# Rescheduling of loads and weight preparation in the chunk-MLP u/gate loop (weight quarters, `lnbc` rows, z staging, the `s4` sum)

A Trainium2 kernel in Tile, reviewed for correctness before it was run.

## The reference

~~~python
import math
import jax, jax.numpy as jnp
from jax import lax
import numpy as np
D_MODEL = 1024
BATCH = 1
SEQ = 1024
DEPTH = 2
DEC_BATCH = 8
DEC_SEQ = 8
PAST_LEN = 8192
PAGE_SIZE = 128
N_MIXERS = 2
N_GLA = (DEPTH + 1) // 2
N_CMLP = DEPTH // 2
GLA_HEADS = 4
GLA_DK = D_MODEL // 2 // GLA_HEADS
GLA_DV = D_MODEL // GLA_HEADS
GLA_KW = GLA_HEADS * GLA_DK
GLA_VW = GLA_HEADS * GLA_DV
GLA_GATE_RANK = 16
GLA_GATE_TAU = 16.0
GLA_CHUNK = 64
GLA_IN_WIDTH = 2 * GLA_KW + 2 * GLA_VW + GLA_GATE_RANK
CMLP_WIDTH = D_MODEL
CMLP_GROUPS = 4
CMLP_GROUP_DIM = CMLP_WIDTH // CMLP_GROUPS
CMLP_CHUNK = 128
EPS = 1e-6
kernel_name = "hybrid_gla_chunkmlp_decode_step"
def rmsnorm(x, g):
    xf = x.astype(jnp.float32)
    y = xf * lax.rsqrt(jnp.mean(xf * xf, axis=-1, keepdims=True) + EPS)
    return (y * g.astype(jnp.float32)).astype(x.dtype)
def layernorm(x, g, b):
    xf = x.astype(jnp.float32)
    mu = jnp.mean(xf, axis=-1, keepdims=True)
    var = jnp.mean(jnp.square(xf - mu), axis=-1, keepdims=True)
    y = (xf - mu) * lax.rsqrt(var + EPS)
    return (y * g.astype(jnp.float32) + b.astype(jnp.float32)).astype(x.dtype)
def gla_chunked(q, k, v, log_a, s0, chunk):
    b, t, h, dk = q.shape
    dv = v.shape[-1]
    n = t // chunk
    def to_chunks(z):
        return z.astype(jnp.float32).reshape(b, n, chunk, h, z.shape[-1]).transpose(1, 0, 3, 2, 4)
    qc, kc, vc, ac = to_chunks(q), to_chunks(k), to_chunks(v), to_chunks(log_a)
    causal = jnp.tril(jnp.ones((chunk, chunk), dtype=bool))
    def step(state, inp):
        qi, ki, vi, ai = inp
        cum = jnp.cumsum(ai, axis=2)
        diff = cum[:, :, :, None, :] - cum[:, :, None, :, :]
        decay = jnp.exp(jnp.where(causal[:, :, None], diff, -jnp.inf))
        scores = jnp.einsum('bhtd,bhsd,bhtsd->bhts', qi, ki, decay)
        o_intra = jnp.einsum('bhts,bhsv->bhtv', scores, vi)
        o_inter = jnp.einsum('bhtd,bhdv->bhtv', qi * jnp.exp(cum), state)
        last = cum[:, :, -1:, :]
        k_dec = ki * jnp.exp(last - cum)
        new_state = jnp.exp(last[:, :, 0, :])[..., None] * state + jnp.einsum('bhsd,bhsv->bhdv', k_dec, vi)
        return new_state, o_intra + o_inter
    s_final, o = lax.scan(step, s0.astype(jnp.float32), (qc, kc, vc, ac))
    o = o.transpose(1, 0, 3, 2, 4).reshape(b, t, h, dv)
    return o, s_final
def gla_mixer(h, s0, w_in, w_a_up, b_a_up, g_onorm, w_out):
    bsz, t, _ = h.shape
    proj = h @ w_in
    q, k, v, gate, a_low = jnp.split(
        proj, [GLA_KW, 2 * GLA_KW, 2 * GLA_KW + GLA_VW, 2 * GLA_KW + 2 * GLA_VW], axis=-1)
    q = q.reshape(bsz, t, GLA_HEADS, GLA_DK) * (GLA_DK ** -0.5)
    k = k.reshape(bsz, t, GLA_HEADS, GLA_DK)
    v = v.reshape(bsz, t, GLA_HEADS, GLA_DV)
    gate_logit = (a_low @ w_a_up + b_a_up).astype(jnp.float32)
    log_a = (jax.nn.log_sigmoid(gate_logit) / GLA_GATE_TAU).reshape(bsz, t, GLA_HEADS, GLA_DK)
    o, s_new = gla_chunked(q, k, v, log_a, s0, math.gcd(t, GLA_CHUNK))
    o = rmsnorm(o, g_onorm).astype(h.dtype)
    o = o.reshape(bsz, t, GLA_VW) * jax.nn.silu(gate)
    return o @ w_out, s_new
def cmlp_mixer(h, w_in, ln_g, ln_b, w_spatial, b_spatial, w_out):
    bsz, t, _ = h.shape
    u, v, gate = jnp.split(h @ w_in, 3, axis=-1)
    v = layernorm(v, ln_g, ln_b)
    c = min(t, CMLP_CHUNK)
    n = t // c
    mask = jnp.tril(jnp.ones((c, c), dtype=w_spatial.dtype))
    ws = w_spatial[:, :c, :c] * mask
    bs = b_spatial[:, :c]
    vg = v.reshape(bsz, n, c, CMLP_GROUPS, CMLP_GROUP_DIM)
    mixed = jnp.einsum('gts,bnsgd->bntgd', ws, vg) + bs.T[:, :, None]
    z = u * mixed.reshape(bsz, t, CMLP_WIDTH) * jax.nn.silu(gate)
    return z @ w_out, v
def trunk(x, gla_states, norm_g, gla_w_in, gla_w_a_up, gla_b_a_up, gla_g_onorm, gla_w_out,
          cmlp_w_in, cmlp_ln_g, cmlp_ln_b, cmlp_w_spatial, cmlp_b_spatial, cmlp_w_out, norm_final):
    new_gla, new_v = [], []
    for i in range(DEPTH):
        h = rmsnorm(x, norm_g[i])
        j = i // N_MIXERS
        if i % N_MIXERS == 0:
            y, s = gla_mixer(h, gla_states[j], gla_w_in[j], gla_w_a_up[j], gla_b_a_up[j],
                             gla_g_onorm[j], gla_w_out[j])
            new_gla.append(s)
        else:
            y, vrows = cmlp_mixer(h, cmlp_w_in[j], cmlp_ln_g[j], cmlp_ln_b[j], cmlp_w_spatial[j],
                                  cmlp_b_spatial[j], cmlp_w_out[j])
            new_v.append(vrows)
        x = x + y
    return rmsnorm(x, norm_final), jnp.stack(new_gla), jnp.stack(new_v)
def setup_inputs(seed: int = 0) -> dict:
    key = jax.random.key(seed)
    ks = jax.random.split(key, 20)
    f32 = jnp.float32
    nrm = lambda k, s, sc: jax.random.normal(k, s, f32) * sc
    return {
        "x_prompt": nrm(ks[0], (BATCH, SEQ, D_MODEL), 1.0),
        "x_sample": nrm(ks[1], (DEC_BATCH, DEC_SEQ, D_MODEL), 1.0),
        "state_gla": nrm(ks[2], (N_GLA, DEC_BATCH, GLA_HEADS, GLA_DK, GLA_DV), 0.5),
        "norm_g": 1.0 + nrm(ks[3], (DEPTH, D_MODEL), 0.02),
        "gla_w_in": nrm(ks[4], (N_GLA, D_MODEL, GLA_IN_WIDTH), D_MODEL ** -0.5),
        "gla_w_a_up": nrm(ks[5], (N_GLA, GLA_GATE_RANK, GLA_KW), GLA_GATE_RANK ** -0.5),
        "gla_b_a_up": nrm(ks[6], (N_GLA, GLA_KW), 0.1),
        "gla_g_onorm": 1.0 + nrm(ks[7], (N_GLA, GLA_DV), 0.02),
        "gla_w_out": nrm(ks[8], (N_GLA, GLA_VW, D_MODEL), GLA_VW ** -0.5),
        "cmlp_w_in": nrm(ks[9], (N_CMLP, D_MODEL, 3 * CMLP_WIDTH), D_MODEL ** -0.5),
        "cmlp_ln_g": 1.0 + nrm(ks[10], (N_CMLP, CMLP_WIDTH), 0.02),
        "cmlp_ln_b": nrm(ks[11], (N_CMLP, CMLP_WIDTH), 0.02),
        "cmlp_w_spatial": nrm(ks[12], (N_CMLP, CMLP_GROUPS, CMLP_CHUNK, CMLP_CHUNK), CMLP_CHUNK ** -0.5),
        "cmlp_b_spatial": 1.0 + nrm(ks[13], (N_CMLP, CMLP_GROUPS, CMLP_CHUNK), 0.02),
        "cmlp_w_out": nrm(ks[14], (N_CMLP, CMLP_WIDTH, D_MODEL), CMLP_WIDTH ** -0.5),
        "norm_final": 1.0 + nrm(ks[15], (D_MODEL,), 0.02),
    }
def reference(x_prompt, x_sample, state_gla, norm_g, gla_w_in, gla_w_a_up, gla_b_a_up, gla_g_onorm,
              gla_w_out, cmlp_w_in, cmlp_ln_g, cmlp_ln_b, cmlp_w_spatial, cmlp_b_spatial, cmlp_w_out,
              norm_final):
    weights = (norm_g, gla_w_in, gla_w_a_up, gla_b_a_up, gla_g_onorm, gla_w_out,
               cmlp_w_in, cmlp_ln_g, cmlp_ln_b, cmlp_w_spatial, cmlp_b_spatial, cmlp_w_out, norm_final)
    zero_state = jnp.zeros((N_GLA, x_prompt.shape[0], GLA_HEADS, GLA_DK, GLA_DV), jnp.float32)
    y_prompt, gla_state_prompt, _ = trunk(x_prompt, zero_state, *weights)
    y_sample, gla_state_sample, cmlp_v_sample = trunk(x_sample, state_gla, *weights)
    return (y_prompt, y_sample, gla_state_prompt, gla_state_sample, cmlp_v_sample)
_first_inputs = setup_inputs
def setup_inputs(seed=0):
    import zlib
    import numpy as np
    out = dict(_first_inputs(seed))
    spreads = {}
    factors = {'gla_g_onorm': 4.619,
     'cmlp_ln_g': 2.92,
     'cmlp_ln_b': 2.83,
     'cmlp_b_spatial': 6.723,
     'norm_final': 2.856}
    for name, (base, spread) in spreads.items():
        noise = np.random.default_rng([zlib.crc32(name.encode()), seed]).standard_normal(out[name].shape)
        drawn = base * np.exp(spread * noise) if base else spread * noise
        out[name] = __import__('jax').numpy.asarray(drawn.astype(out[name].dtype))
    for name, factor in factors.items():
        out[name] = (out[name] * factor).astype(out[name].dtype)
    return out
_narrow_inputs = setup_inputs
def setup_inputs(seed=0):
    out = dict(_narrow_inputs(seed))
    wider = {'cmlp_ln_g': 3.29, 'cmlp_ln_b': 3.28, 'cmlp_b_spatial': 4.48, 'norm_final': 3.21}
    for name, times in wider.items():
        mean = out[name].mean()
        out[name] = (mean + times * (out[name] - mean)).astype(out[name].dtype)
    return out
_drawn_inputs = setup_inputs
def setup_inputs(seed=0):
    import zlib
    import numpy as np
    out = dict(_drawn_inputs(seed))
    spreads = {}
    factors = {}
    for name, (base, spread) in spreads.items():
        noise = np.random.default_rng([zlib.crc32(name.encode()), seed]).standard_normal(out[name].shape)
        drawn = base * np.exp(spread * noise) if base else spread * noise
        out[name] = __import__('jax').numpy.asarray(drawn.astype(out[name].dtype))
    for name, factor in factors.items():
        out[name] = (out[name] * factor).astype(out[name].dtype)
    return out
~~~

## The kernel before

This version passed the check below.

Parts that the change does not touch are left out, as marked.

~~~python
from contextlib import ExitStack, contextmanager
import concourse.bass as bass
import concourse.tile as tile
from concourse import mybir
from concourse._compat import with_exitstack
F32 = mybir.dt.float32
F32R = mybir.dt.float32r
U8 = mybir.dt.uint8
AF = mybir.ActivationFunctionType
ALU = mybir.AluOpType
PSUM = bass.MemoryType.PSUM
P = 128
D = 1024
KT = 8
HEADS = 4
DV = 256
EPS = 1e-6
ITAU = 1.0 / 16.0
QSCALE = 128.0 ** -0.5
SEQ = 1024
NB = 8
NS = 64
T = SEQ + NS
PIECES = [(0, 384, 3), (384, 384, 3), (768, 320, 2)]
NPMAX = 384
LOW = 16
WARM, AHEAD, LOW0 = 9, 5, 3
LEVELS = [(2, 64), (4, 8), (2, 32), (4, 2), (1, 1)]
@with_exitstack
def trunk_kernel(ctx: ExitStack, tc: tile.TileContext, a: dict):
    nc = tc.nc
    V, A, G, PE, SP = nc.vector, nc.scalar, nc.gpsimd, nc.tensor, nc.sync
    def pool(name, space=None, stack=ctx):
        kw = {} if space is None else {"space": space}
        return stack.enter_context(tc.tile_pool(name=name, bufs=1, reuse_waits="tile", **kw))
    @contextmanager
    def in_order():
# ... lines 38 to 42 left out
        for i in traced[start:]:
            if i.engine in last:
                tc.add_manual_dep(i, last[i.engine], mybir.DependencyInfo(mybir.DependencyClass.NoSync,
# ... lines 46 to 51 left out
    NPIECE = range(len(PIECES))
    size = [n for _, n, _ in PIECES]
    def ps(tag, name, bufs=2):
        return pp.tile([P, 512], F32, tag=tag, bufs=bufs, name=name)
    def const(name, shape, into, dt=F32):
        t = into.tile(shape, dt, tag=name, name=name)
# ... lines 58 to 65 left out
    rows_ = cp.tile([P, 8], F32, tag="rows", name="rows")
# ... lines 67 to 73 left out
    v_d = nc.dram_tensor("v_spill", (HEADS, 32, 2 * DV), F32, kind="Internal").ap()
    ones_r = cp.tile([P, P], F32R, tag="onesr", name="ones_r")
    V.memset(ones_r.bitcast(F32), 1.0)
    ones = ones_r.bitcast(F32)
    rs = [cp.tile([P, n], F32, tag=f"rs{p}", name=f"rs{p}") for p, n in enumerate(size)]
    rtm = cp.tile([P, 9], F32, tag="rtm", name="rtm")
    ws_ = {}
    raws = {}
    def load_w(blk, i):
        n = 256 + (LOW if blk == 1 else 0)
        raws[blk, i] = wp.tile([P, 2, 256 + LOW], F32, tag="raw", bufs=3, name=f"wr{blk}_{i}")[:, :, :n]
        SP.dma_start(raws[blk, i], a["w272"][i] if blk == 1 else a["w256"][blk, i])
    def fetch_w(blk, qs=range(4)):
        for i in qs:
# ... lines 88 to 91 left out
            w = wp.tile([P, 2, 2, 256 + LOW], F32R, tag="w", bufs=8, name=f"w{blk}_{i}")[:, :, :, :n]
# ... lines 93 to 95 left out
    def passes(kt, w, act, col):
        wh = w[kt // 2][:, 0, kt % 2, col:col + P]
        wl = w[kt // 2][:, 1, kt % 2, col:col + P]
        return (wh, act[:, 0, kt, :]), (wh, act[:, 1, kt, :]), (wl, act[:, 0, kt, :])
    def fm_block(w, col, act, p, into="mm"):
        acc = (ps(into, "fm") if isinstance(into, str) else into)[:, :size[p]]
        k = 0
# ... lines 103 to 119 left out
    def side_by_side(act, name, into):
        hs = into.tile([P, KT, 2, NS], F32R, tag="hs", name=name)
# ... lines 122 to 148 left out
    def act_slot(p, name):
        return ap_.tile([P, 2, KT, size[p]], F32R, tag=f"act{p}", name=name)
    def split(slot, kt, src, scale=None):
        hi, lo = slot[:, 0, kt, :], slot[:, 1, kt, :]
        if scale is None:
            A.activation(hi, src, AF.Copy)
            V.tensor_tensor(lo, src, hi.bitcast(F32), ALU.subtract)
# ... lines 156 to 160 left out
    alow = [gc.tile([P, n], F32R, tag=f"alow{p}", name=f"alow{p}") for p, n in enumerate(size)]
    wup = gc.tile([P, 512], F32R, tag="wup", name="wup")
    alt = gc.tile([P, 9, LOW], F32, tag="alt", name="alt")
    def gq(tag, name, bufs):
        return gc.tile([P, NPMAX], F32, tag=tag, bufs=bufs, name=name)
# ... lines 166 to 168 left out
    xs = [p1.tile([P, KT, n], F32, tag=f"x{p}", name=f"x{p}") for p, n in enumerate(size)]
# ... lines 170 to 172 left out
    def split_x(p, i):
        for kt in (2 * i, 2 * i + 1):
            split(h0[p], kt, xs[p][:, kt, :], ng[:, 0, kt:kt + 1])
    def squares_x(p):
        n = size[p]
        acc = gq("k", f"acc{p}", 4)[:, :n]
        for kt in range(KT):
            sq = acc if kt == 0 else p1.tile([P, NPMAX], F32, tag="sq", bufs=3, name="sq")[:, :n]
# ... lines 181 to 184 left out
    def rstd_x(p, acc, ms, t):
        n = size[p]
        ssq = ps("misc", "ssq")[:, :n]
        PE.matmul(ssq, ones, acc, start=True, stop=True)
        rstd(ssq, D, rs[p], ms[:, :n], t[:, :n])
    def a_low(p):
        _, n, nch = PIECES[p]
        pa = ps("misc", "pa")[:LOW, :n]
        for c in range(nch):
            PE.transpose(pa[:, c * P:(c + 1) * P], alt[:, 3 * p + c, :], ident)
        if p == 2:
            PE.transpose(pa[:, nch * P:], alt[:NS, 8, :], ident[:NS, :NS])
        A.activation(alow[p][0:LOW], pa, AF.Copy)
        V.tensor_tensor(alow[p][32:32 + LOW], pa, alow[p][0:LOW].bitcast(F32), ALU.subtract)
        A.activation(alow[p][64:64 + LOW], pa, AF.Copy)
    q, k, v, gate = {}, {}, {}, {}
    def evac_qk(h, p, j, acc):
        t = gq("qk"[j], "qk"[j] + f"{h}_{p}", 4)[:, :size[p]]
        if j == 0:
            V.scalar_tensor_tensor(t, acc, QSCALE, rs[p], ALU.mult, ALU.mult)
        else:
            V.tensor_tensor(t, acc, rs[p], ALU.mult)
        (q, k)[j][h, p] = t
    warm = ps("misc", "warm")
# ... lines 209 to 220 left out
    for kt in range(KT):
        for j in range(2):
            for i, (lhs, rhs) in enumerate(passes(kt, ws_[0], h0[0], j * P)):
                PE.matmul(first[j], lhs, rhs, start=(kt + i == 0), stop=(kt == KT - 1 and i == 2))
    for i in range(4):
# ... lines 226 to 228 left out
    lvmask, smask, idmask = (gc.tile([P, n], U8, tag=t, name=t) for t, n in (("lv", 448), ("scan", 448), ("id", P)))
    for i, t in enumerate((lvmask, smask)):
        f = wp.tile([P, 512], F32, tag="raw", bufs=3, name="mask")[:, :448]
# ... lines 232 to 234 left out
    scT = [gc.tile([P, 3, P], F32, tag=f"scT{i}", name=f"scT{i}") for i in range(2)]
    scS = [gc.tile([P, NS], F32, tag=f"scS{i}", name=f"scS{i}") for i in range(2)]
# ... lines 237 to 240 left out
    wupf = p1.tile([P, 512], F32, tag="wupf", name="wupf")
# ... lines 242 to 249 left out
    rstd_x(0, acc0, *(p1.tile([P, NPMAX], F32, tag=t, name=t) for t in ("ms", "t")))
# ... lines 251 to 254 left out
    wide = pp.tile([P, 2, 512], F32, tag="sc4", name="third")
# ... lines 256 to 259 left out
    rstd_x(1, acc1, *(p1.tile([P, NPMAX], F32, tag=t, name=t) for t in ("ms", "t")))
# ... lines 261 to 266 left out
    def gt(tag, name, bufs, shape=(P, NPMAX)):
        into = gc if tag in ("v", "la", "e", "cum", "dec") else gp
        return into.tile(list(shape), F32, tag=tag, bufs=bufs, name=name)
    og_d = a["og_spill"]
# ... lines 271 to 294 left out
    def sample_values(h):
        vr = v[h, "r"]
        vx = v[h, "s"] = gp.tile([P, 2, DV], F32R, tag="vx", name="vx")
# ... lines 298 to 300 left out
    def gate_group(h, p, j):
# ... lines 302 to 304 left out
        acc = fm_block(ws_[3 * h + 2], j * P, h0[p], p)
        V.tensor_tensor(gate[h][:, j, t0:t0 + n], acc, rs[p], ALU.mult)
        if (p, j) == (2, 1):
            A.activation(gate[h], gate[h], AF.Silu)
            log_exp_tables()
    def block_groups(blk):
# ... lines 311 to 316 left out
        else:
            gs = [lambda p=p, j=j: gate_group(h, p, j) for p in NPIECE for j in range(2)]
        nxt = blk + 1
        out = []
        for i, g in enumerate(gs):
            def run(g=g, i=i):
                g()
                if i < 4:
                    fetch_w(nxt, [i])
                if blk == 1 and i in (5, 8):
                    a_low(i // 3)
            out.append(run)
        return out
    class Piece:
# ... lines 331 to 368 left out
        def level_prep(self, kind, m):
# ... lines 370 to 381 left out
            elif kind == 4:
                nl = np_ if m > 2 else n
                nb = nl // (4 * m)
                xe = gt("xe", f"xe{m}", 2)[:, :nl]
                cs = cum[:, :nl].rearrange("p (b t) -> p b t", t=m)
                V.tensor_tensor(xe.rearrange("p (b t) -> p b t", t=m), cs[:, :, m - 1:m].to_broadcast([P, 4 * nb, m]),
                                cs, ALU.subtract)
                A.activation(xe, xe, AF.Exp, scale=ITAU)
                G.tensor_tensor(xe, xe, kt_[:, :nl], ALU.mult)
# ... lines 391 to 401 left out
            else:
# ... lines 403 to 408 left out
                hi, lo = (gp.tile([P, 576], F32R, tag=f"x1{t}", name=f"x1{t}")[:, :n + n // 2] for t in "hl")
# ... lines 410 to 412 left out
        def level(self, kind, m):
# ... lines 414 to 417 left out
            if kind == 2:
                self.bank = pp.tile([P, 4, 256], F32, tag="sc4", name=f"sc{m}")
# ... lines 420 to 427 left out
            if kind == 4:
# ... lines 429 to 438 left out
                for dst, src, rows in sets:
                    nc_, w = src.shape[1], src.shape[2]
                    d4 = dst.rearrange("p c (b e) -> p c b e", e=4 * m)
                    s4 = src.rearrange("p c (b e) -> p c b e", e=6 * m)
                    m4 = lvmask[:rows, mo:mo + w].rearrange("p (o b e) -> p o b e", o=1, e=6 * m)
                    for lo, hi, i in [(0, 3 * m, 0), (3 * m, 5 * m, 1), (5 * m, 6 * m, 2)]:
                        V.copy_predicated(d4[:, :, :, (i + 1) * m:],
                                          m4[:, :, :, lo:hi].to_broadcast([rows, nc_, w // (6 * m), hi - lo]),
                                          s4[:, :, :, lo:hi])
                return
            hi, lo = x
            bank = pp.tile([P, 4, 256], F32, tag="sc4", name="sc1").rearrange("p (a b) t -> p a (b t)", a=2)
            for part, t in enumerate((hi, lo)):
                PE.matmul(bank[:, 0, :n], ones_r, t[:, :n], start=(part == 0), stop=(part == 1))
                PE.matmul(bank[:, 1, :n // 2], ones_r, t[:, n:], start=(part == 0), stop=(part == 1))
# ... lines 454 to 470 left out
        def transposes(self):
# ... lines 472 to 477 left out
            if self.samp:
# ... lines 479 to 481 left out
                self.kds = gp.tile([P, 2 * P], F32R, tag="sq", bufs=2, name="kds")
# ... lines 483 to 487 left out
        def out_chunk(self, c):
# ... lines 489 to 492 left out
            vc = v[h, 3 * p + c]
            cs = slice(c * P, (c + 1) * P)
            state = states.get(h)
            pst = ps("misc", "pst")[:, :DV]
            PE.matmul(pst, self.kdT[:, cs], vc, start=True, stop=True)
            new = gt("state", "state", 2, (P, DV))
            if start:
# ... lines 500 to 502 left out
            for j in range(2):
                js = slice(j * P, (j + 1) * P)
                PE.matmul(self.po[j][:, cs], vc[:, js], scT[(3 * h + p) % 2][:, c, :], start=True, stop=start)
                if not start:
                    PE.matmul(self.po[j][:, cs], state[:, js], self.qd[:, cs], start=False, stop=True)
            states[h] = new
            if self.samp and c == self.nch - 1:
# ... lines 510 to 514 left out
        def sample_intra(self):
            for j in range(2):
                PE.matmul(self.po[j][:, self.np_:self.n], v[self.h, 8][:, j * P:(j + 1) * P], scS[self.h % 2],
                          start=True, stop=False)
        def sample_prep(self, i):
            self.kdm = getattr(self, "kdm", {})
            for b in (2 * i, 2 * i + 1):
                t = gp.tile([P, P], F32R, tag="kdm", bufs=2, name="kdm")
                A.activation(t, self.kds[:, b // 4 * P:b // 4 * P + P].bitcast(F32), AF.Copy, scale=rowmask[:, b % 4:b % 4 + 1])
                self.kdm[b] = t
        def sample_pair(self, i):
# ... lines 526 to 528 left out
            for b in (2 * i, 2 * i + 1):
                bs = slice(np_ + 8 * b, np_ + 8 * b + 8)
                for j in range(2):
                    PE.matmul(self.po[j][:, bs], st[:, b % 2, j * P:(j + 1) * P], self.qd[:, bs],
                              start=False, stop=(b == NB - 1))
            pst = ps("misc", "psts").rearrange("p (b d) -> p b d", b=2)
            for b in (2 * i, 2 * i + 1):
# ... lines 536 to 540 left out
        def squares(self):
# ... lines 542 to 546 left out
            self.sqr = [gp.tile([P, 576], F32R, tag=f"x1{t}", name=f"sq{t}")[:, :n] for t in "hl"]
            A.activation(self.sqr[0], self.sq[0], AF.Copy)
            G.tensor_tensor(self.sqr[1], self.sq[0], self.sqr[0].bitcast(F32), ALU.subtract)
        def finish(self):
            h, p, n, t0 = self.h, self.p, self.n, self.t0
            ssq = ps("misc", "ssqo")[:, :n]
            for i, t in enumerate(self.sqr):
                PE.matmul(ssq, ones_r, t, start=(i == 0), stop=(i == 1))
            y = gt("e", "rso", 1)[:, :n]
            rstd(ssq, DV, y, self.sq[1], self.sq[0])
            for j in range(2):
# ... lines 558 to 562 left out
                else:
                    split(og[p], 2 * h + j, o)
        def level_units(self):
            return [(lambda l=l: self.level_prep(*l), lambda l=l: self.level(*l)) for l in LEVELS]
# ... lines 567 to 585 left out
    def og_fetch(p, kts):
        t0, n, _ = PIECES[p]
        for kt in kts:
            ogr[p, kt] = wp.tile([P, 512], F32, tag="raw", bufs=3, name="ogr")[:, :n]
            SP.dma_start(ogr[p, kt], og_d[:, kt, t0:t0 + n])
    def og_split(p, kts):
        if p not in og:
            og[p] = act_slot(p, f"og{p}")
        for kt in kts:
            split(og[p], kt, ogr[p, kt])
    def og_load(p):
        for kts in (range(3), range(3, 6)):
            og_fetch(p, kts)
            og_split(p, kts)
    def x1_early(p, m):
        t0, n, _ = PIECES[p]
        r = wp.tile([P, 512], F32, tag="raw", bufs=3, name="x1r")[:, :n]
# ... lines 603 to 605 left out
    def merge(x, y):
        keyed = [((i + 0.5) / len(x), 0, u) for i, u in enumerate(x)] + [((i + 0.5) / len(y), 1, u) for i, u in enumerate(y)]
        return [u for _, _, u in sorted(keyed, key=lambda e: e[:2])]
    pieces = [[Piece(h, p) for p in NPIECE] for h in range(HEADS)]
    prev = None
    none = lambda: None
    flat = [pc for row in pieces for pc in row]
    units = []
    for i, pc in enumerate(flat):
        us = pc.level_units()
        if i + 1 < len(flat):
# ... lines 617 to 624 left out
    ahead = block_groups(1)
    for i, g in enumerate(ahead[:AHEAD]):
        g()
        if i == LOW0:
# ... lines 629 to 635 left out
    LEAD = 3
    seq = []
    for h in range(HEADS):
        us = units[3 * h] + units[3 * h + 1] + units[3 * h + 2]
        cut = len(units[3 * h])
        used = next(i for i, u in enumerate(us) if u[1] == pieces[h][0].finish) - 1
        parts = [(0, cut, block_groups(3 * h + 1) if h else ahead[AHEAD:]), (cut, used, block_groups(3 * h + 2))]
        if h + 1 < HEADS:
# ... lines 644 to 657 left out
        for lo, hi, fill in parts:
            for i, f in enumerate(fill):
                at.setdefault(lo + (i * (hi - lo)) // len(fill), []).append(f)
        for i, u in enumerate(us):
            seq.append(("u", u))
            seq += [("f", f) for f in at.get(i, [])]
# ... lines 664 to 679 left out
    def tmp(tag, bufs, n, name=None):
        return tp_.tile([P, NPMAX], F32, tag=tag, bufs=bufs, name=name or tag)[:, :n]
    def out_proj(base, act, resid, done, seq, gain=None):
        st = ExitStack()
        rp = pool(f"raw{base}", stack=st)
        op = pool(f"sums{base}", stack=st)
        raw = [rp.tile([P, KT, n], F32, tag=f"raw{p}", name=f"x{base}_{p}") for p, n in enumerate(size)]
        acc = [op.tile([P, n], F32, tag=f"acc{p}", name=f"acc{p}") for p, n in enumerate(size)]
        late, last = [], {}
        def rstd_tail(p):
            n = size[p]
            ssq = ps("misc", "ssq")[:, :n]
            PE.matmul(ssq, ones, acc[p], start=True, stop=p not in last)
            if p in last:
                PE.matmul(ssq, ones, last[p], start=False, stop=True)
            rstd(ssq, D, rs[p], tmp("sq", 2, n, "ms"), tmp("hn", 2, n, "t"))
        def square(p, m):
            sq = acc[p] if m == 0 else tmp("sq", 2, size[p])
            A.activation(sq, raw[p][:, m, :], AF.Square)
            if m == KT - 1 and gain is not None and p in (2,):
                last[p] = sq
            elif m:
                total = acc[p] if m < KT - 1 else tmp("hn", 2, size[p], "total")
                (V if gain is not None and p == 2 or m == KT - 1 else G).tensor_tensor(total, acc[p], sq, ALU.add)
                acc[p] = total
            if gain is not None:
                A.activation(raw[p][:, m, :], raw[p][:, m, :], AF.Copy, scale=gain[:, m:m + 1])
        for item in seq:
            if item[0] == "w":
                fetch_w(item[1], item[2])
                continue
            if item[0] == "x":
                p, ms = item[1:]
                SP.dma_start(raw[p][:, :ms, :], a["x1_spill"][:, :ms, PIECES[p][0]:PIECES[p][0] + size[p]])
                for m in range(ms):
                    square(p, m)
# ... lines 716 to 719 left out
            SP.dma_start(r, resid[:, m, t0:t0 + n])
            pa = fm_block(ws_[base + m // 2], (m % 2) * P, act[p], p)
            if late:
                late.pop()()
            V.tensor_tensor(raw[p][:, m, :], pa, r, ALU.add)
            square(p, m)
            yield p, m, raw[p]
            if m == KT - 1:
                late.append(lambda p=p: done(p, raw[p], rstd_tail))
        late.pop()()
        st.close()
    def rows(blk, nxt=None):
        out = []
        for i, (p, j) in enumerate((p, j) for p in NPIECE for j in range(2)):
            out.append((p, 2 * blk + j))
            if nxt is not None and i < 4:
                out.append(("w", nxt, [i]))
        return out
    h1 = [None] * 3
    held = []
    def x1_done(p, raw, rstd_tail):
        h1[p] = act_slot(p, f"h1_{p}")
        for kt in range(KT):
            split(h1[p], kt, raw[:, kt, :], ng[:, 1, kt:kt + 1])
        if p < 2:
            rstd_tail(p)
            return
        held.append(rstd_tail)
    seq = [(2, 0), (2, 1), ("w", 14, range(4)), ("x", 0, 4), (2, 2), (2, 3), ("w", 15, range(4)), ("x", 1, 4)]
    for p, m, raw in out_proj(12, og, a["xt"], x1_done, seq + rows(2) + rows(3, 16)):
        t0, n, _ = PIECES[p]
        SP.dma_start(a["x1_spill"][:, m, t0:t0 + n], raw[:, m, :])
    kp = pool("sums23")
    st4 = ExitStack()
    mp = pool("mlp", stack=st4)
    v_d2 = nc.dram_tensor("v1_spill", (T, D), F32, kind="Internal").ap()
    z_d = nc.dram_tensor("z_spill", (P, KT, T), F32, kind="Internal").ap()
    lng = const("lng", [P, KT], mp)
    lnb = const("lnb", [P, KT], mp)
    ws = const("ws", [P, 4, P], mp)
    wss = mp.tile([P, 4, NS], F32, tag="wss", name="wss")
    G.memset(wss[NS:P], 0.0)
    SP.dma_start(wss[:NS], a["wss"])
    bs = const("bs", [P, 4, P], mp)
    triu = tmp("ld", 3, P, "triu")
    SP.dma_start(triu, a["triu"])
# ... lines 766 to 769 left out
    mv = mp.tile([P, 9, 2], F32, tag="mv", name="mv")
    V.memset(mv, 1.0)
    lr, lt, lm = (mp.tile([P, 9], F32, tag=t, name=t) for t in ("lr", "lt", "lm"))
    rsum = mp.tile([P, 4, P], F32, tag="rsum", name="rsum")
    tsum = [(kp if i in (1, 2) else mp).tile([P, 2, 4, NPMAX], F32R, tag=f"tsum{i}", name=f"tsum{i}") for i in range(4)]
# ... lines 775 to 777 left out
    stats = [vp.tile([P, 4, 6], F32, tag=f"st{i}", name=f"st{i}")[:P if i < 8 else NS] for i in range(9)]
# ... lines 779 to 781 left out
    def token_sums(k):
        x = vp.tile([P, 2, 2, NPMAX], F32, tag="xsum", name="xsum")
# ... lines 784 to 786 left out
        yield
        b11, b21, b12, b22 = x[:, 0, 0, :], x[:, 0, 1, :], x[:, 1, 0, :], x[:, 1, 1, :]
        for e in range(2):
            A.activation(x[:, :, e, :], x[:, :, e, :], AF.Copy, scale=ng[:, 1, 2 * k + e:2 * k + e + 1])
# ... lines 791 to 796 left out
        split_to(tsum[2], k, b12)
        G.tensor_tensor(b21, b21, b22, ALU.subtract)
        yield
        split_to(tsum[1], k, b22)
        yield
        split_to(tsum[3], k, b21)
        yield
    def raw_quarters(blk):
        rw = mp.tile([P, 4, 2, 256], F32, tag="rawq", name="rawq")
        for i in range(4):
            SP.dma_start(rw[:, i], a["w256"][blk, i])
        return rw
    def parts_of(src):
        w = wp.tile([P, 2, 4, P], F32R, tag="w", bufs=8, name="wq")
        A.activation(w[:, 0], src, AF.Copy)
        V.tensor_tensor(w[:, 1], src, w[:, 0].bitcast(F32), ALU.subtract)
        return w
    class Quarters:
        def __init__(self, blk):
            self.rw = raw_quarters(blk)
            rw = self.rw
            self.q = {(1, 1): rw[:, :, 0, :P], (1, 2): rw[:, :, 1, :P], (2, 1): rw[:, :, 0, P:], (2, 2): rw[:, :, 1, P:]}
            self.w = {}
        def sum(self, x, y, op):
            t = wp.tile([P, 4, P], F32, tag="raw", bufs=3, name="qsum")
            G.tensor_tensor(t, x, y, op)
            return t
        def sums(self, key):
            q = self.q
            x, y, op = {"s1": (q[2, 1], q[2, 2], ALU.add), "s2": (self.w.get("s1"), q[1, 1], ALU.subtract),
                        "s3": (q[1, 1], q[2, 1], ALU.subtract), "s4": (q[1, 2], self.w.get("s2"), ALU.subtract)}[key]
            self.w[key] = self.sum(x, y, op)
        def parts(self, key):
            self.w[key] = parts_of(self.w[key])
        def plain(self, *keys):
            for k in keys:
                self.w[k] = parts_of(self.q[k])
    def quarter(p, e):
        return [(h1[p][:, 0, 2 * k + e, :], h1[p][:, 1, 2 * k + e, :]) for k in range(4)]
    class Halves:
        def __init__(self, *tiles):
            self.tiles = tiles
        def __getitem__(self, i):
            return self.tiles[i[2] // 4][i[0], i[1], i[2] % 4, i[3]]
    def product(acc, w, b, start=True):
        for k in range(4):
            wh, wl, (bh, bl) = w[:, 0, k, :], w[:, 1, k, :], b[k]
            for i, (lhs, rhs) in enumerate(((wh, bh), (wh, bl), (wl, bh))):
                PE.matmul(acc, lhs, rhs, start=start and k + i == 0, stop=k + i == 5, skip_group_check=not start)
    order = ExitStack()
    order.enter_context(in_order())
    steps = (s for k in range(4) for s in token_sums(k))
    nxt = None
    for blk in range(16, 20):
        cs = slice((blk - 16) * 256, (blk - 15) * 256)
        for i in range(9):
            t = vp.tile([P, 256], F32, tag="vt", bufs=4, name="vt")
# ... lines 854 to 861 left out
            V.bn_stats(stats[i][:, blk - 16, :], t)
            SP.dma_start(v_d2[i * P:i * P + t.shape[0], cs], t)
            if blk < 19:
                if i in (0, 1, 2):
                    load_w(blk + 1, i)
                if i in (2, 3, 4, 5):
                    fetch_w(blk + 1, [i - 2])
                    if i == 2:
                        load_w(blk + 1, 3)
            if (blk, i) == (16, 3):
                held.pop()(2)
# ... lines 873 to 876 left out
            if (blk, i) == (18, 4):
                nxt = Quarters(20)
            if blk == 19:
                if i == 0:
                    nxt.sums("s1")
                elif i == 1:
                    nxt.sums("s2")
                elif i == 2:
                    nxt.sums("s3")
                    nxt.parts("s1")
                elif i == 3:
                    nxt.sums("s4")
                    nxt.parts("s2")
                elif i in (4, 5):
                    nxt.parts(("s3", "s4")[i - 4])
                V.bn_aggr(mv[:stats[i].shape[0], i, :], stats[i])
    pr = ps("misc", "pr")
# ... lines 894 to 899 left out
    A.activation(lr, lt, AF.Exp, scale=-0.5)
    V.tensor_tensor(lt, lr, lr, ALU.mult)
    V.scalar_tensor_tensor(lt, lt, -0.5, lm, ALU.mult, ALU.mult)
    V.scalar_tensor_tensor(lr, lt, 1.5, lr, ALU.add, ALU.mult)
    V.tensor_tensor(lr, lr, rtm, ALU.mult)
    V.scalar_tensor_tensor(lt, mv[:, :, 0], -1.0, lr, ALU.mult, ALU.mult)
    nxt.plain((1, 1))
    st5.close()
    st6 = ExitStack()
    up = pool("ugate", stack=st6)
    def v_load(m):
        t = up.tile([P, 9, P], F32, tag="vm", bufs=2, name="vm")
        fs = slice(m * P, (m + 1) * P)
        G.memset(t[NS:P, 8, :], 0.0)
        SP.dma_start(t[:, 0:8, :], v_d2[:SEQ, fs].rearrange("(c q) d -> q c d", q=P))
        SP.dma_start(t[:NS, 8, :], v_d2[SEQ:, fs])
        return t
    def v_norm(t, chunks=range(9)):
        for i in chunks:
            r = P if i < 8 else NS
            A.activation(t[:r, i, :], t[:r, i, :], AF.Identity, bias=lt[:r, i:i + 1], scale=lr[:r, i:i + 1])
    def v_out(m, vm):
        cs = slice(m * P, (m + 1) * P)
        bc = tmp("ld", 3, NPMAX, "bc")[:NS].rearrange("p (o t) -> p o t", o=3)
        SP.dma_start(bc[:, 0:2, :], a["lnbc"][m])
        G.tensor_tensor(bc[:, 2, :], vm[:NS, 8, :], bc[:, 0, :], ALU.mult)
        G.tensor_tensor(bc[:, 2, :], bc[:, 2, :], bc[:, 1, :], ALU.add)
        SP.dma_start(a["v_out"][:, cs], bc[:, 2, :])
    def mixed(dst, vm, g, m, bias, c0, nch, sample):
        pm = ps("o", "mix")
        for c in range(nch):
            PE.matmul(pm[:, c * P:(c + 1) * P], vm[:, c0 + c, :], ws[:, g, :], start=True, stop=True)
        n = nch * P
        if sample:
            PE.matmul(pm[:, n:n + NS], vm[:, 8, :], wss[:, g, :], start=True, stop=True)
        V.scalar_tensor_tensor(dst[:, :n].rearrange("p (c t) -> p c t", c=nch),
                               pm[:, :n].rearrange("p (c t) -> p c t", c=nch), lng[:, m:m + 1],
                               over(bias, nch), ALU.mult, ALU.add)
        if sample:
            V.scalar_tensor_tensor(dst[:, n:n + NS].rearrange("p (b t) -> p b t", b=NB),
                                   pm[:, n:n + NS].rearrange("p (b t) -> p b t", b=NB), lng[:, m:m + 1],
                                   over(bias[:, :8], NB), ALU.mult, ALU.add)
    zs = [None] * 3
    vm = v_load(0)
    N = NPMAX
    tq = [[(t[:, 0, k, :], t[:, 1, k, :]) for k in range(4)] for t in tsum]
    b11, b21, b22 = quarter(0, 0), quarter(0, 1), quarter(1, 1)
    late = None
    for m in range(KT):
        cur, w, g, more = nxt, nxt.w, m // 2, m + 1 < KT
        bias = up.tile([P, P], F32, tag="bias", bufs=2, name="bias")
        zt = up.tile([P, 2, N], F32, tag="zt", name="zt")
        sg = up.tile([P, 2, N], F32, tag="sg", name="sg")
        if more:
            vnext = v_load(m + 1)
        pb, pe = ps("misc", "pb")[:, :N], ps("misc", "pe")[:, :N]
        p6, p1 = tmp("sq", 2, N, "p6"), tmp("sq", 2, N, "p1")
        product(pb, w["s2"], tq[1])
        if late is not None:
            late()
        V.scalar_tensor_tensor(bias, rsum[:, g, :], lnb[:, m:m + 1], bs[:, g, :], ALU.mult, ALU.add)
        A.activation(p6, pb, AF.Copy)
        if m:
            v_out(m, vm)
            if more:
                nxt = Quarters(21 + m)
        product(pe, w["s3"], tq[2])
        A.activation(sg[:, 1, :], pe, AF.Copy)
        if not more:
            zs[0] = Halves(tsum[1], tsum[2])
            stage = mp.tile([P, 5, N], F32, tag="rawq", name="zstage")
            SP.dma_start(stage, z_d[:, 0:5, 0:N])
            rest = [wp.tile([P, N], F32, tag="raw", bufs=3, name="zmore") for _ in range(2)]
            for i, t in enumerate(rest):
                SP.dma_start(t, z_d[:, 5 + i, 0:N])
            load_w(28, 0)
        if m == 0:
            v_norm(vm)
        elif more:
            v_norm(vnext, range(6))
        product(pb, w["s1"], tq[0], start=False)
        V.tensor_tensor(sg[:, 1, :], sg[:, 1, :], pb, ALU.add)
        pa = ps("mm", "p1")[:, :N]
        product(pa, w[1, 1], b11)
        A.activation(p1, pa, AF.Copy)
        if m == 0:
            cur.plain((2, 2), (1, 2), (2, 1))
        if more:
            v_norm(vnext, range(9) if m == 0 else range(6, 9))
        if m == 0:
            v_out(m, vm)
            nxt = Quarters(21 + m)
        G.tensor_tensor(p6, p6, p1, ALU.add)
        G.tensor_tensor(sg[:, 1, :], sg[:, 1, :], p1, ALU.add)
        G.tensor_tensor(sg[:, 1, :], sg[:, 1, :], rs[1], ALU.mult)
        for p in range(2):
            mixed(zt[:, p, :], vm, g, m, bias, 3 * p, 3, False)
        if not more:
            for kt in range(3):
                split(zs[0], kt, stage[:, kt, :])
        product(pb, w["s4"], b22, start=False)
        V.tensor_tensor(p1, p1, pb, ALU.add)
        G.tensor_tensor(zt[:, 1, :], zt[:, 1, :], p1, ALU.mult)
        if not more:
            for kt in range(3, 7):
                split(zs[0], kt, stage[:, kt, :] if kt < 5 else rest[kt - 5])
            load_w(28, 1)
            load_w(28, 2)
        product(pe, w[2, 2], tq[3], start=False)
        V.tensor_tensor(sg[:, 0, :], p6, pe, ALU.add)
        V.tensor_tensor(sg[:, 0, :], sg[:, 0, :], rs[0], ALU.mult)
        A.activation(sg, sg, AF.Silu)
        if more:
            nxt.sums("s1")
            nxt.sums("s2")
        G.tensor_tensor(sg[:, 1, :], sg[:, 1, :], rs[1], ALU.mult)
        if not more:
            fetch_w(28, [0])
            load_w(28, 3)
        product(pa, w[1, 2], b21, start=False)
        V.tensor_tensor(zt[:, 0, :], pa, zt[:, 0, :], ALU.mult)
        V.tensor_tensor(sg[:, 0, :], sg[:, 0, :], rs[0], ALU.mult)
        z2 = tmp("ld", 3, size[2], "z2")
        mixed(z2, vm, g, m, bias, 6, 2, True)
        V.tensor_tensor(zt, zt, sg, ALU.mult)
        for p in range(2):
            SP.dma_start(z_d[:, m, N * p:N * p + N], zt[:, p, :])
        if more:
            nxt.sums("s3")
            nxt.sums("s4")
            for key in ("s2", "s1", "s3"):
                nxt.parts(key)
        else:
            split(zs[0], 7, zt[:, 0, :])
            fetch_w(28, [1, 2, 3])
        u = ps("mm", "u")[:, :size[2]]
        product(u, w[1, 1], quarter(2, 0))
        product(u, w[1, 2], quarter(2, 1), start=False)
        V.tensor_tensor(z2, u, z2, ALU.mult)
        if more:
            nxt.parts("s4")
            nxt.plain((1, 1), (1, 2))
        ga = ps("mm", "gate")[:, :size[2]]
        product(ga, w[2, 1], quarter(2, 0))
        product(ga, w[2, 2], quarter(2, 1), start=False)
        s2 = tmp("hn", 2, size[2], "sg2")
        def late(m=m, ga=ga, s2=s2, z2=z2, q=nxt if more else None):
            V.tensor_tensor(s2, ga, rs[2], ALU.mult)
            if q is not None:
                q.plain((2, 2))
            A.activation(s2, s2, AF.Silu)
            if q is not None:
                q.plain((2, 1))
            G.tensor_tensor(s2, s2, rs[2], ALU.mult)
            V.tensor_tensor(z2, z2, s2, ALU.mult)
            SP.dma_start(z_d[:, m, 2 * N:], z2)
        if more:
            vm = vnext
    late()
    order.close()
    st6.close()
    st4.close()
    st7 = ExitStack()
    zp = pool("zstage", stack=st7)
    for p in (1, 2):
        t0, n, _ = PIECES[p]
        zs[p] = act_slot(p, f"zs{p}")
        for i in range(2):
            t = zp.tile([P, 4, N], F32, tag="z", bufs=3, name="z")[:, :, :n]
            SP.dma_start(t, z_d[:, 4 * i:4 * i + 4, t0:t0 + n])
            for kt in range(4):
                split(zs[p], 4 * i + kt, t[:, kt, :])
    def x2_done(p, raw, rstd_tail):
        t0, n, _ = PIECES[p]
        rstd_tail(p)
        for kt in range(KT):
            (G if (kt % 3 == 2 if p != 1 else kt % 3) else V).tensor_tensor(raw[:, kt, :], raw[:, kt, :], rs[p], ALU.mult)
            if kt % 2:
                SP.dma_start(a["y"][:, kt - 1:kt + 1, t0:t0 + n], raw[:, kt - 1:kt + 1, :])
    log_exp_tables()
    seq = rows(0, 29) + rows(1, 30) + [("w", 31, range(4))] + [(p, m) for p in NPIECE for m in range(4, KT)]
    for _ in out_proj(28, zs, a["x1_spill"], x2_done, seq, gain=ng[:, 2, :]):
        pass
    st7.close()
def _layout(i):
# ... lines 1085 to 1123 left out
    vecs = [norms.reshape(3 * KT, P).T, i["gla_b_a_up"][0].reshape(HEADS, P).T, i["gla_g_onorm"][0].reshape(2, P).T,
            rowmask, np.full((P, 1), 1.0, f), np.full((P, 1), EPS, f)]
    up, gap = i["gla_w_a_up"][0], np.zeros((32 - LOW, 512), f)
    wst = i["cmlp_w_spatial"][0].transpose(2, 0, 1)
    wss = np.zeros((NS, 4, NS), f)
# ... lines 1129 to 1133 left out
    return {
# ... lines 1135 to 1137 left out
        "w272": c(tiled(np.concatenate([blocks[1], w_in[:, 3072:]], 1))),
        "wup": c(np.concatenate([up, gap, up, gap, up], 0)),
        "ident": np.eye(P, dtype=f),
        "masks": c(np.stack([np.concatenate(lv, 1).astype(f), scan], 1)),
# ... lines 1142 to 1150 left out
_OUTS = {
    "y": (P, KT, T),
    "state_p": (HEADS, P, DV),
    "state_s": (HEADS, NB, P, DV),
    "v_out": (NS, D),
}
_SPILL = {"og_spill": (P, KT, T), "x1_spill": (P, KT, T), "r_spill": (1, T)}
def kernel(**inputs):
# ... lines 1159 to 1161 left out
    arrays = _layout({k: np.asarray(v) for k, v in inputs.items()})
    nc = bacc.Bacc("TRN2", target_bir_lowering=False, num_devices=1)
    aps = {}
    for name, v in arrays.items():
        aps[name] = nc.dram_tensor(name, v.shape, mybir.dt.from_np(v.dtype), kind="ExternalInput").ap()
    for name, shape in _OUTS.items():
        aps[name] = nc.dram_tensor(name, shape, F32, kind="ExternalOutput").ap()
    for name, shape in _SPILL.items():
        aps[name] = nc.dram_tensor(name, shape, F32, kind="Internal").ap()
# ... lines 1171 to 1174 left out
    return (
# ... lines 1176 to 1178 left out
        np.ascontiguousarray(r["state_s"].transpose(1, 0, 2, 3)).reshape(1, NB, HEADS, P, DV),
        r["v_out"].reshape(1, NB, 8, D),
    )
~~~

## The change

The change starts DMA loads of the eight-trip u/gate loop earlier, so that weight sums and the last trip's z splits do not wait for data. The next block's `Quarters` load moves into `late()`, right after the last read of the previous raw weights, and `late()` returns the new object (or the z staging tile on the last trip). The `lnbc` rows are fetched at the top of each trip, and the `s4` sum gets its own buffer so that it no longer waits for one of the three `raw` slots. On the first trip the plain quarter splits are spread between products, and on the last trip the first `w28` split moves behind a product.

~~~diff
--- before.py
+++ after.py
@@ -816,17 +816,17 @@
             self.rw = raw_quarters(blk)
             rw = self.rw
             self.q = {(1, 1): rw[:, :, 0, :P], (1, 2): rw[:, :, 1, :P], (2, 1): rw[:, :, 0, P:], (2, 2): rw[:, :, 1, P:]}
             self.w = {}
-        def sum(self, x, y, op):
-            t = wp.tile([P, 4, P], F32, tag="raw", bufs=3, name="qsum")
+        def sum(self, x, y, op, into=None):
+            t = into.tile([P, 4, P], F32, tag="s4", name="qs4") if into else wp.tile([P, 4, P], F32, tag="raw", bufs=3, name="qsum")
             G.tensor_tensor(t, x, y, op)
             return t
-        def sums(self, key):
+        def sums(self, key, into=None):
             q = self.q
             x, y, op = {"s1": (q[2, 1], q[2, 2], ALU.add), "s2": (self.w.get("s1"), q[1, 1], ALU.subtract),
                         "s3": (q[1, 1], q[2, 1], ALU.subtract), "s4": (q[1, 2], self.w.get("s2"), ALU.subtract)}[key]
-            self.w[key] = self.sum(x, y, op)
+            self.w[key] = self.sum(x, y, op, into)
         def parts(self, key):
             self.w[key] = parts_of(self.w[key])
         def plain(self, *keys):
             for k in keys:
@@ -917,15 +917,16 @@
     def v_norm(t, chunks=range(9)):
         for i in chunks:
             r = P if i < 8 else NS
             A.activation(t[:r, i, :], t[:r, i, :], AF.Identity, bias=lt[:r, i:i + 1], scale=lr[:r, i:i + 1])
-    def v_out(m, vm):
-        cs = slice(m * P, (m + 1) * P)
+    def v_out_load(m):
         bc = tmp("ld", 3, NPMAX, "bc")[:NS].rearrange("p (o t) -> p o t", o=3)
         SP.dma_start(bc[:, 0:2, :], a["lnbc"][m])
+        return bc
+    def v_out(m, vm, bc):
         G.tensor_tensor(bc[:, 2, :], vm[:NS, 8, :], bc[:, 0, :], ALU.mult)
         G.tensor_tensor(bc[:, 2, :], bc[:, 2, :], bc[:, 1, :], ALU.add)
-        SP.dma_start(a["v_out"][:, cs], bc[:, 2, :])
+        SP.dma_start(a["v_out"][:, m * P:(m + 1) * P], bc[:, 2, :])
     def mixed(dst, vm, g, m, bias, c0, nch, sample):
         pm = ps("o", "mix")
         for c in range(nch):
             PE.matmul(pm[:, c * P:(c + 1) * P], vm[:, c0 + c, :], ws[:, g, :], start=True, stop=True)
@@ -951,30 +952,31 @@
         zt = up.tile([P, 2, N], F32, tag="zt", name="zt")
         sg = up.tile([P, 2, N], F32, tag="sg", name="sg")
         if more:
             vnext = v_load(m + 1)
+        else:
+            rest = [wp.tile([P, N], F32, tag="raw", bufs=3, name="zmore") for _ in range(2)]
+            for i, t in enumerate(rest):
+                SP.dma_start(t, z_d[:, 5 + i, 0:N])
+            load_w(28, 0)
+        bc = v_out_load(m)
         pb, pe = ps("misc", "pb")[:, :N], ps("misc", "pe")[:, :N]
         p6, p1 = tmp("sq", 2, N, "p6"), tmp("sq", 2, N, "p1")
         product(pb, w["s2"], tq[1])
-        if late is not None:
-            late()
+        if m:
+            nxt = late()
         V.scalar_tensor_tensor(bias, rsum[:, g, :], lnb[:, m:m + 1], bs[:, g, :], ALU.mult, ALU.add)
         A.activation(p6, pb, AF.Copy)
         if m:
-            v_out(m, vm)
-            if more:
-                nxt = Quarters(21 + m)
+            v_out(m, vm, bc)
+        else:
+            cur.plain((2, 2))
         product(pe, w["s3"], tq[2])
         A.activation(sg[:, 1, :], pe, AF.Copy)
         if not more:
             zs[0] = Halves(tsum[1], tsum[2])
-            stage = mp.tile([P, 5, N], F32, tag="rawq", name="zstage")
-            SP.dma_start(stage, z_d[:, 0:5, 0:N])
-            rest = [wp.tile([P, N], F32, tag="raw", bufs=3, name="zmore") for _ in range(2)]
-            for i, t in enumerate(rest):
-                SP.dma_start(t, z_d[:, 5 + i, 0:N])
-            load_w(28, 0)
         if m == 0:
+            cur.plain((1, 2))
             v_norm(vm)
         elif more:
             v_norm(vnext, range(6))
         product(pb, w["s1"], tq[0], start=False)
@@ -982,28 +984,28 @@
         pa = ps("mm", "p1")[:, :N]
         product(pa, w[1, 1], b11)
         A.activation(p1, pa, AF.Copy)
         if m == 0:
-            cur.plain((2, 2), (1, 2), (2, 1))
+            cur.plain((2, 1))
+            nxt = Quarters(21)
         if more:
             v_norm(vnext, range(9) if m == 0 else range(6, 9))
         if m == 0:
-            v_out(m, vm)
-            nxt = Quarters(21 + m)
+            v_out(m, vm, bc)
         G.tensor_tensor(p6, p6, p1, ALU.add)
         G.tensor_tensor(sg[:, 1, :], sg[:, 1, :], p1, ALU.add)
         G.tensor_tensor(sg[:, 1, :], sg[:, 1, :], rs[1], ALU.mult)
         for p in range(2):
             mixed(zt[:, p, :], vm, g, m, bias, 3 * p, 3, False)
         if not more:
             for kt in range(3):
-                split(zs[0], kt, stage[:, kt, :])
+                split(zs[0], kt, nxt[:, kt, :])
         product(pb, w["s4"], b22, start=False)
         V.tensor_tensor(p1, p1, pb, ALU.add)
         G.tensor_tensor(zt[:, 1, :], zt[:, 1, :], p1, ALU.mult)
         if not more:
             for kt in range(3, 7):
-                split(zs[0], kt, stage[:, kt, :] if kt < 5 else rest[kt - 5])
+                split(zs[0], kt, nxt[:, kt, :] if kt < 5 else rest[kt - 5])
             load_w(28, 1)
             load_w(28, 2)
         product(pe, w[2, 2], tq[3], start=False)
         V.tensor_tensor(sg[:, 0, :], p6, pe, ALU.add)
@@ -1012,22 +1014,22 @@
         if more:
             nxt.sums("s1")
             nxt.sums("s2")
         G.tensor_tensor(sg[:, 1, :], sg[:, 1, :], rs[1], ALU.mult)
+        product(pa, w[1, 2], b21, start=False)
+        V.tensor_tensor(zt[:, 0, :], pa, zt[:, 0, :], ALU.mult)
+        V.tensor_tensor(sg[:, 0, :], sg[:, 0, :], rs[0], ALU.mult)
         if not more:
             fetch_w(28, [0])
             load_w(28, 3)
-        product(pa, w[1, 2], b21, start=False)
-        V.tensor_tensor(zt[:, 0, :], pa, zt[:, 0, :], ALU.mult)
-        V.tensor_tensor(sg[:, 0, :], sg[:, 0, :], rs[0], ALU.mult)
         z2 = tmp("ld", 3, size[2], "z2")
         mixed(z2, vm, g, m, bias, 6, 2, True)
         V.tensor_tensor(zt, zt, sg, ALU.mult)
         for p in range(2):
             SP.dma_start(z_d[:, m, N * p:N * p + N], zt[:, p, :])
         if more:
             nxt.sums("s3")
-            nxt.sums("s4")
+            nxt.sums("s4", up)
             for key in ("s2", "s1", "s3"):
                 nxt.parts(key)
         else:
             split(zs[0], 7, zt[:, 0, :])
@@ -1043,17 +1045,24 @@
         product(ga, w[2, 1], quarter(2, 0))
         product(ga, w[2, 2], quarter(2, 1), start=False)
         s2 = tmp("hn", 2, size[2], "sg2")
         def late(m=m, ga=ga, s2=s2, z2=z2, q=nxt if more else None):
+            nxt = None
             V.tensor_tensor(s2, ga, rs[2], ALU.mult)
             if q is not None:
                 q.plain((2, 2))
             A.activation(s2, s2, AF.Silu)
             if q is not None:
                 q.plain((2, 1))
+                if m + 2 < KT:
+                    nxt = Quarters(22 + m)
+                else:
+                    nxt = mp.tile([P, 5, N], F32, tag="rawq", name="zstage")
+                    SP.dma_start(nxt, z_d[:, 0:5, 0:N])
             G.tensor_tensor(s2, s2, rs[2], ALU.mult)
             V.tensor_tensor(z2, z2, s2, ALU.mult)
             SP.dma_start(z_d[:, m, 2 * N:], z2)
+            return nxt
         if more:
             vm = vnext
     late()
     order.close()
~~~

## The check

The check is the build for the chip, then a run in the instruction-level simulator with its race detector on. The run must end, and the outputs must be finite and agree with the reference within bounds. The ways it can end:

A. it passes
B. a data race: two accesses to the same memory (SBUF, PSUM or DRAM) that nothing orders, a PSUM bank conflict among them
C. a semaphore race: a wait that different increments can meet, or an increment or clear that is not ordered with a wait and can change what the wait sees
D. deadlock or hang: instructions wait on each other for ever, whether the build finds the cycle, the simulator stops, or the run times out
E. NaN or inf turns up in an output or on the way
F. wrong values: finite, but they differ from the reference by more than the check allows
G. a read of memory that was never written or still holds another tile's data, or an access out of bounds
H. the build refuses the kernel: no space, an operand or instruction that the hardware rules do not allow, or a check of the builder such as low-precision accumulation
I. the chip stops the program with an error

## The review, before the run

The loop runs inside `in_order()`, so each engine keeps trace order. The main risk is an instruction waiting for a slot whose release sits behind that instruction on the same engine.

**`rawq`, one slot.** `Quarters(21+m)` is read by four `sums` and `plain((1,1), (1,2))` in trip m. Its last reads are `q.plain((2, 2))` and `q.plain((2, 1))` in `late`, run in trip m+1. `nxt = Quarters(22 + m)` is traced after both. SP therefore waits only for A and V work that needs nothing later from SP. On trip 0, `cur.plain((2, 1))` precedes `Quarters(21)`, and Q20's sums finished in block 19.

**Which object is which.** `cur, w` are bound before `nxt = late()`, so trip m multiplies Q(20+m) and prepares Q(21+m). `late` of m=5 loads block 27. `late` of m=6 has m+2=8, so it returns `zstage`, which trip 7 reads as `nxt[:, kt, :]`. Trip 7 binds `q=None`, and the final `late()` touches no weights. All keys of `w` exist when used: `(2,2)` and `(2,1)` are added to the same dictionary.

**`raw`, three slots.** `s1`, `s2`, `s3` take three, and `s4` now goes to `up`. All three are read out by `parts` in the same trip. Trip 7 puts `zmore`, `zmore` and `wr28_0` there. `load_w(28, 1)` and `(28, 2)` wait for the splits of kt 5 and 6, traced earlier. `load_w(28, 3)` follows `fetch_w(28, [0])`. No cycle.

**`s4`, one slot.** It is written by G and read by `parts("s4")` in the same trip, so the next write comes a trip later. `s4` still reads `w["s2"]` before `parts` replaces it.

**`w`, eight slots.** When `late` runs, six are live for Q(21+m): `s1` to `s4`, `(1,1)`, `(1,2)`. The other two come from the old `(2,2)` and `(2,1)`, whose last use is the `ga` product of the previous trip. On trip 0, five Q20 tiles plus three plain ones make eight. On trip 7 the four `w28` tiles fit in slots freed by `s2`, `s3`, `s1`, `s4`.

**`ld`, three slots.** `bc(m)` is now written before `late` consumes `z2(m-1)`. Live are `z2(m-1)`, `bc(m)`, and then `z2(m)`: exactly three. Older `bc(m-1)` and `z2(m-2)` were released by stores earlier in the SP stream.

**DRAM.** `rest` reads `z_d` rows 5 and 6, columns 0 to 383. Row 6 was stored in trip 6, earlier in the trace. `zstage` reads rows 0 to 4. The pending `z2` store writes row 6 from column 768, disjoint from both. The RAW ordering is the kind the previous version already relied on.

**PSUM.** PE's product order and the banks `pb`, `pe`, `pa`, `u`, `ga` are unchanged. `product(pa, w[1, 2], …)` only moves relative to `fetch_w`, which issues no matmul.

**In-place reuse.** `zs[0]` overwrites `tsum[1]` and `tsum[2]` after `tq[1]` and `tq[2]` were consumed, as before. `vm[:NS, 8]` is normalised before `v_out`.

**Numerics.** Operands and operations are the same, so rounding is too.

**Least trusted place: SBUF space.** `up` grows from 16,384 to 18,432 bytes per partition. Estimated from the tiles: constants about 5.1 K, `wp` 41,344, activations 69,632, `tp_` 10,752, `kp` 24,576, `mp` about 40.3 K. With `up` the total is about 210,100. The Trainium skill's SBUF page gives about 208 KiB usable (212,992 bytes). The final projection, which already passed, needs about 209,000 on the same base. The new peak therefore exceeds a proven one by only about 1.1 KB, and less than 3 KB remain for omitted lines.

Chances: A 85%, B 2%, C 1%, D 4%, E 0.5%, F 1.5%, G 1%, H 4.5%, I 0.5%.

Forecast: A

## The result

The version passed the check. It also gave the right result on a Trainium2 chip.

## Why

The change moves work in time, not in meaning. Every product keeps its operands and its place in PE order, and every sum keeps its inputs. It had to keep each engine from waiting on something queued behind it. The run and the race detector found no fault.

**`rawq`, one slot.** From block 21 on, the last reads of a raw weight tile are `q.plain((2, 2))` and `q.plain((2, 1))` in `late`. The load `nxt = Quarters(22 + m)` is traced after both. SP waits there for A and V work that needs nothing SP issues later. Indices agree: `late` of trip m-1 returns `Quarters(21 + m)`, which trip m sums, while `cur, w` were bound before `nxt = late()`. For m=6, `m + 2 < KT` is false, so trip 7 receives `zstage` and reads `nxt[:, kt, :]`. Had the test been `m + 1 < KT`, trip 7 would have indexed a `Quarters` object, which has no `__getitem__` (not run).

**`raw`, three slots.** `s1`, `s2` and `s3` fill them, and `nxt.sums("s4", up)` takes its own slot. `s4` still reads the raw `s2`, because it is traced before `parts("s2")` replaces it. At the top of trip 7 two `zmore` tiles and `load_w(28, 0)` take exactly these three, freed by trip 6's `parts`.

A fourth load there would have closed a cycle, given that `in_order()` keeps each engine in trace order (not run). The waiter, `load_w(28, 1)` on SP, would come first in the code. Behind it on SP is the `zstage` load in `late`. Later still come the splits that would free a slot: those of kt 5 and 6 follow the split of kt 0 on A and V, which needs `zstage`. `fetch_w(28, [0])` is later again. SP would wait for a slot whose release needs a load queued behind SP's own wait. In the code as written, `load_w(28, 1)` and `load_w(28, 2)` follow those splits.

**`ld`, three slots.** `bc(m)` is loaded before `late` stores `z2(m-1)`. These two need different slots, and they have them. With one slot, the earlier `bc` load on SP would wait for the later `z2` store on the same engine (not run).

**`w`, eight slots.** At `late`, six tiles of the next block are live. The two plain tiles take the slots of the old `(2, 2)` and `(2, 1)`, last used by the two `ga` products, which are traced before `late`. On trip 0, five tiles plus three plain ones make eight.

**`z_d`.** The early `rest` loads read rows 5 and 6, columns 0 to 383. Trip 6's store of those columns of row 6 is traced before trip 7's loads. One trip earlier, row 6 would not yet have been written (not run). The pending `z2` store of row 6 starts at column 768, so it does not overlap.

**In-place reuse.** `zs[0]` writes over `tsum[1]` and `tsum[2]`. Their last products, `product(pb, w["s2"], tq[1])` and `product(pe, w["s3"], tq[2])`, are traced before the splits.

**Space.** The new `s4` tile adds 2,048 bytes per partition to `up`. The build accepted it; the actual free space is not printed.

The evidence does not settle how much of the ordering rests on the omitted lines of `in_order` and `fetch_w`, or whether the kernel became faster: no times are shown.

## On a chip

A simulator pass leaves open how DMA stores and loads really overlap: the Trainium skill's page on DMA says that only the completion semaphore, not a shared queue, orders a load after an earlier store, which matters for `z_d` here. The chip result reported for this version was right, but how often it was run there is not shown.

## The review in hindsight

The forecast was right. The deciding steps were the trip-by-trip binding of `nxt`, with `zstage` reaching trip 7, and the slot counts that looked for a waiter queued ahead of its own release. The `raw` count in trip 7 mattered most, since three early loads fit and a fourth would not.

One count was loose. The review says of `ld`: "Live are `z2(m-1)`, `bc(m)`, and then `z2(m)`: exactly three." In code order the `z2(m-1)` store is inside `late()`, ahead of the `mixed(z2, …)` that first writes `z2(m)`. So by this count no more than two must be live at once for progress inside the loop, and the third slot lets work overlap (two slots were not run). The error was on the safe side.

Naming SBUF space as the least trusted place was reasonable, because the estimate left less than 3 KB for lines not visible. The comparison with the final projection, a peak that had already passed, was a second support, though the new peak was estimated at about 1.1 KB above it.

## What to carry to other kernels

When a load is hoisted, find the instruction that frees its slot and follow what that instruction waits for. Where each engine keeps code order, as here, check that this chain does not come back to something queued behind the load on its own engine; if it does, the kernel deadlocks. When a variable is handed from one trip to the next through a closure, write out which block each of the first and last trips holds. A new buffer needs a byte count against the usable size, and a comparison with the largest peak that has already been built.
